# A change to a kernel

A Trainium2 kernel in raw Bass for eight cores. Each change is traced through the code before it is run; then its result is given, and at the end why.

## The inputs

From the reference program:

~~~python
D_MODEL = 1024
BATCH = 16
SEQ = 2048
DEPTH = 2
N_MIXERS = 2
N_HGRN_LAYERS = (DEPTH + N_MIXERS - 1) // N_MIXERS
N_CONV_LAYERS = DEPTH // N_MIXERS
MEM_LEN = 256
HGRN_HEADS = 8
HGRN_DIM = D_MODEL // HGRN_HEADS
HGRN_CHUNK = 64
CONV_WIDTH = 31
XATTN_HEADS = 4
XATTN_DIM = D_MODEL // XATTN_HEADS
D_FF = 2816
RMS_EPS = 1e-6
LN_EPS = 1e-5
kernel_name = "hgrn2_conformer_conv_interleaved_macaron_memxattn"
def setup_inputs(seed: int = 0) -> dict:
    key = jax.random.key(seed)
    ks = iter(jax.random.split(key, 40))
    D, F, L = D_MODEL, D_FF, DEPTH
    nA, nB = N_HGRN_LAYERS, N_CONV_LAYERS
    def w(shape, fan_in):
        return jax.random.normal(next(ks), shape, jnp.float32) * (fan_in ** -0.5)
    def gain(shape):
        return 1.0 + 0.02 * jax.random.normal(next(ks), shape, jnp.float32)
    def bias(shape):
        return 0.02 * jax.random.normal(next(ks), shape, jnp.float32)
    return {
        "x": jax.random.normal(next(ks), (BATCH, SEQ, D), jnp.float32),
        "mem": jax.random.normal(next(ks), (BATCH, MEM_LEN, D), jnp.float32),
        "ffn1_norm": gain((L, D)),
        "ffn1_w_in": w((L, D, 2 * F), D),
        "ffn1_w_out": w((L, F, D), F),
        "mix_norm": gain((L, D)),
        "hgrn_w_in": w((nA, D, 4 * D), D),
        "hgrn_head_norm": gain((nA, D)),
        "hgrn_w_out": w((nA, D, D), D),
        "hgrn_lb_logits": 0.1 * jax.random.normal(next(ks), (nA + 1, D), jnp.float32),
        "conv_w_in": w((nB, D, 2 * D), D),
        "conv_b_in": bias((nB, 2 * D)),
        "conv_dw": w((nB, CONV_WIDTH, D), CONV_WIDTH),
        "conv_dw_b": bias((nB, D)),
        "conv_ln_g": gain((nB, D)),
        "conv_ln_b": bias((nB, D)),
        "conv_w_out": w((nB, D, D), D),
        "conv_b_out": bias((nB, D)),
        "xattn_norm": gain((L, D)),
        "xattn_wq": w((L, D, D), D),
        "xattn_wkv": w((L, D, 2 * D), D),
        "xattn_wo": w((L, D, D), D),
        "ffn2_norm": gain((L, D)),
        "ffn2_w_in": w((L, D, 2 * F), D),
        "ffn2_w_out": w((L, F, D), F),
        "mem_norm": gain((D,)),
        "final_norm": gain((D,)),
    }
~~~

## The kernel

This version passes the check below. Parts that the changes do not touch are left out, as marked.

~~~python
import numpy as np
import concourse.bass as bass
import concourse.mybir as mybir
from concourse.bass_utils import run_bass_kernel_spmd
F32 = mybir.dt.float32
BF16 = mybir.dt.bfloat16
AF = mybir.ActivationFunctionType
ALU = mybir.AluOpType
D = 1024
KC = 8
FF = 2816
FC = 22
# ... lines 13 to 16 left out
RMS_EPS = 1e-6
# ... lines 18 to 22 left out
ENGS = ("pe", "act", "dve", "pool", "sp")
class Bank:
    __slots__ = ("vid", "i", "n", "lo")
    def __init__(self, vid, n, lo):
        self.vid = vid
        self.i = None
# ... lines 29 to 37 stand in the diff
    TBL_COST = 1300.0
    TBL_AGE = 6000.0
    TBL_LOOK = 1300.0
    def __init__(self):
        self.ops = []
        self.last_w = {}
# ... lines 44 to 46 left out
    def bank(self, n=1, lo=0):
# ... lines 48 to 50 left out
    def op(self, eng, fn, reads=(), writes=(), dma=False, d=None, nbytes=0, tbl=None, part=False, after=(), brk=False):
        idx = len(self.ops)
        deps = set(after)
        bank = None
        for k in reads:
            w = self.last_w.get(k)
            if w is not None:
                deps.add(w)
            if k[0] == "ps":
                bank = k[1]
                self.bank_ops.setdefault(bank, []).append(idx)
        for k in writes:
            w = self.last_w.get(k)
            if w is not None:
                deps.add(w)
            deps.update(self.readers.get(k, ()))
            if k[0] == "ps":
                bank = k[1]
# ... lines 69 to 77 stand in the diff
        for k in writes:
            self.last_w[k] = idx
            self.readers[k] = set()
        return idx
    def schedule(self):
        import heapq
        ops = self.ops
        node_of = [0] * len(ops)
        nodes = []
        cur_pe = None
        for i, o in enumerate(ops):
            if o["eng"] == "pe" and cur_pe is not None and o["bank"] == nodes[cur_pe]["bank"] and not o["brk"]:
                n = cur_pe
                nodes[n]["ops"].append(i)
            else:
                n = len(nodes)
                nodes.append(dict(eng=o["eng"], ops=[i], bank=o["bank"], pri=i, tbl=o["tbl"], load=None))
                if o["eng"] == "pe":
# ... lines 96 to 129 left out
        ready = {e: [] for e in ENGS}
# ... lines 131 to 139 left out
        while left:
# ... lines 141 to 152 left out
            while future[e] and future[e][0][0] <= t:
                _, ni = heapq.heappop(future[e])
# ... lines 155 to 159 left out
            if e == "act" and ready[e]:
                cand = sorted(ready[e])
                ok = [c for c in cand if nodes[c[1]]["tbl"] in (None, table)]
                first = cand[0]
# ... lines 164 to 222 left out
            end = tpick + dur
            tfree[e] = end
            if ops[n["ops"][0]]["dma"]:
                nb = ops[n["ops"][0]]["nbytes"]
                dma_free = max(dma_free, end) + nb / self.DMA_BW
                done = dma_free + self.DMA_LAT
            else:
                done = end + (self.PE_LAT if e == "pe" else self.XLAT)
            n["done"] = done
            n["sched"] = True
            n["start"] = tpick
            order[e].extend(n["ops"])
            left -= 1
            b = n["bank"]
            if b is not None:
                bank_left[b] -= 1
                if bank_left[b] == 0:
                    k = b.i
                    holders.discard(b)
                    for q in range(k, k + b.n):
                        phys[q]["busy"] = None
                        phys[q]["free"] = max(nodes[x]["done"] for x in bank_nodes[b])
                        phys[q]["prev"] = b
# ... lines 246 to 252 stand in the diff
            for q in prev:
                ops[nodes[ni]["ops"][0]]["deps"].update(self.bank_ops[q])
        for n in nodes:
            ops[n["ops"][0]]["load"] = n["load"]
        self.order = order
        self.span = max(n["done"] for n in nodes)
        self.nodes = nodes
        return order
    def emit(self, sems, dma_sems):
        ops = self.ops
        order = self.schedule()
        prev = None
        for i in order["pool"]:
            if not ops[i]["dma"]:
                if prev is not None and (ops[i]["part"] or ops[prev]["part"]):
                    ops[i]["deps"].add(prev)
# ... lines 269 to 299 left out
        for e in ENGS:
            for i in order[e]:
                o = ops[i]
                if o["dma"]:
# ... lines 304 to 307 left out
                    o["sem"] = ("dma", s)
                    o["val"] = slot_cnt[s]
                elif o["signal"]:
                    cnt[e] += 1
                    o["sem"] = ("eng", e)
# ... lines 313 to 316 left out
        def semobj(s):
            return dma_sems[s[1]] if s[0] == "dma" else sems[s[1]]
        def run(eng_name, eng):
            waited = {}
            for i in order[eng_name]:
# ... lines 322 to 334 left out
                for s, v in need.items():
                    if waited.get(s, 0) >= v:
                        continue
                    eng.wait_ge(semobj(s), v)
# ... lines 339 to 344 left out
            for i in order[eng_name]:
                o = ops[i]
                if o["dma"]:
                    s = o["sem"]
                    if waited.get(s, 0) < o["val"]:
                        eng.wait_ge(semobj(s), o["val"])
                        waited[s] = o["val"]
        return run
class ABuf:
    def __init__(self, arena, off_bytes, n, dtype):
        esz = 4 if dtype == F32 else 2
        assert off_bytes % 4 == 0
        nb = n * esz
        assert nb % 4 == 0
        self.off = off_bytes
        self.esz = esz
        self.n = n
        a = arena[:, off_bytes // 4:(off_bytes + nb) // 4]
        self.ap = a if dtype == F32 else a.bitcast(BF16)
        assert tuple(self.ap.shape) == (128, n), (self.ap.shape, n)
    def keys(self, lo=0, hi=None):
        hi = self.n if hi is None else hi
        b0 = self.off + lo * self.esz
        b1 = self.off + hi * self.esz
        return [("pg", i) for i in range(b0 // PG, (b1 - 1) // PG + 1)]
class Carver:
    def __init__(self, arena, nbytes):
        self.arena = arena
        self.nbytes = nbytes
        self.off = 0
    base = 0
    def reset(self):
        self.off = self.base
    def take(self, n, dtype):
        esz = 4 if dtype == F32 else 2
        nb = (n * esz + PG - 1) // PG * PG
        assert self.off + nb <= self.nbytes, ("arena overflow", self.off, nb, self.nbytes)
        b = ABuf(self.arena, self.off, n, dtype)
        self.off += nb
        return b
def build(T=2048, NSEQ=2, stages=None, dump=None):
    NT = T // 128
    NB = T // 512
# ... lines 388 to 413 left out
    HNT_B = KC * T * 2
    ARENA_B = HNT_B + 92 * 1024
    from contextlib import ExitStack
    es = ExitStack()
    with es:
        def sb(name, shape, dt):
            return es.enter_context(nc.sbuf_tensor(name, list(shape), dt))
        h = sb("h", [128, NT, D], F32)
        arena = sb("arena", [128, ARENA_B // 4], F32)
        gB = sb("gB", [128, 2, D], F32)
        hn_tok = sb("hn_tok", [128, 2, D], BF16)
        junk = sb("junk", [128, D], BF16)
        ident = sb("ident", [128, 128], BF16)
        ones = sb("ones", [128, 128], BF16)
        maskT = sb("maskT", [128, 128], BF16)
        stat = sb("stat", [128, 3, 32], F32)
# ... lines 430 to 433 left out
        mhalf = sb("mhalf", [128, 4], F32)
        ps = es.enter_context(nc.psum_tensor("ps", [128, 8, 512], F32))
# ... lines 436 to 438 left out
        P = Prog()
        CV = Carver(arena, ARENA_B)
        CV.base = HNT_B
        hnT_buf = ABuf(arena, 0, KC * T, BF16)
        hnT = hnT_buf.ap.rearrange("p (c t) -> p c t", t=T)
# ... lines 444 to 450 stand in the diff
            return [("ps", b)]
        def psb(b):
            return ps[:, b.i, :]
        def psb16(b):
            return ps[:, b.i, :].bitcast(BF16)
        def load_x_tile(sq, tt, after=()):
            return P.op("sp", lambda e: e.dma_start(out=h[:, tt, :], in_=x_d[sq, tt * 128:(tt + 1) * 128, :]), writes=[("h", tt)], dma=True, nbytes=1 << 19, after=after)
        P.op("pool", lambda e: e.memset(identf[:], 0.0), writes=identf_b.keys(), d=280)
        P.op("pool", lambda e: e.affine_select(out=identf[:], in_=identf[:], pattern=[[-1, 128]], compare_op=ALU.not_equal, fill=1.0, base=0, channel_multiplier=1), reads=identf_b.keys(), writes=identf_b.keys(), d=280)
        P.op("pool", lambda e: e.tensor_copy(out=ident[:], in_=identf[:]), reads=identf_b.keys(), writes=["ident"], d=280)
# ... lines 461 to 465 left out
        P.op("pool", lambda e: e.memset(mhalf[:], -0.5), writes=["mhalf"], d=100)
        def load_gain(slot, src, after=()):
            P.op("sp", lambda e: e.dma_start(out=gB[:, slot, :], in_=src.partition_broadcast(128)), writes=[("gB", slot)], dma=True, nbytes=1 << 19, after=after)
        gslot = [0]
        early = stages and stages[0] == "ffn1_0"
        x_at = [load_x_tile(0, 0)]
        if early:
            g_first = gslot[0] % 2
            gslot[0] += 1
# ... lines 475 to 484 stand in the diff
            load_gain(g, gain_src, after)
            return g
        def tile_rstd(tt):
            norm_stats(h[:, tt, :], tt, [("h", tt)])
            rstd_of(tt, 1, tt)
# ... lines 490 to 492 left out
        def norm_block(blk, g, skip_rstd=False):
            if not skip_rstd:
                block_rstd(blk)
            for tt in range(blk * 4, blk * 4 + 4):
                s = tt % 2
                P.op("dve", lambda e, tt=tt, s=s: e.scalar_tensor_tensor(out=hn_tok[:, s, :], in0=h[:, tt, :], scalar=stat[:, 2, tt:tt + 1], in1=gB[:, g, :], op0=ALU.mult, op1=ALU.mult),
                     reads=[("h", tt), ("rstd", tt), ("gB", g)], writes=[("hn_tok", s)], d=1280)
# ... lines 500 to 506 stand in the diff
                else:
                    fn = lambda e, tt=tt, b=b: e.tensor_copy(out=hnT[:, :, tt * 128:(tt + 1) * 128], in_=psb16(b).rearrange("p (c t) -> p c t", t=128))
                P.op(eng, fn, d=(1060 if eng == "act" else 700), reads=psk(b), writes=[k for c in range(KC) for k in hnT_buf.keys(c * T + tt * 128, c * T + (tt + 1) * 128)])
        fin_stage = [ABuf(arena, HNT_B + i * 4096, D, F32) for i in range(6)]
        def final_block(blk, g, sq_i):
            for tt in range(blk * 4, blk * 4 + 4):
                fs = fin_stage[tt % 3 + (3 if tt >= NT // 2 else 0)]
                tile_rstd(tt)
                P.op("dve", lambda e, tt=tt, fs=fs: e.scalar_tensor_tensor(out=fs.ap, in0=h[:, tt, :], scalar=stat[:, 2, tt:tt + 1], in1=gB[:, g, :], op0=ALU.mult, op1=ALU.mult),
                     reads=[("h", tt), ("rstd", tt), ("gB", g)], writes=fs.keys(), d=1280)
                P.op("sp", lambda e, tt=tt, fs=fs: e.dma_start(out=y_d[sq_i, tt * 128:(tt + 1) * 128, :], in_=fs.ap), reads=fs.keys(), writes=[("y", sq_i, tt)], dma=True, nbytes=1 << 19)
                if sq_i + 1 < NSEQ:
                    load_x_tile(sq_i + 1, tt)
        def hnT_keys(blk):
            if blk not in hk_cache:
                hk_cache[blk] = [k for c in range(KC) for k in hnT_buf.keys(c * T + blk * 512, c * T + (blk + 1) * 512)]
            return hk_cache[blk]
        hk_cache = {}
        def wload(dst_ap, src_ap, wkeys, after=()):
            return P.op("pool", lambda e: e.dma_start(out=dst_ap, in_=src_ap), writes=wkeys, dma=True, nbytes=int(np.prod(dst_ap.shape)) * 4, after=after)
# ... lines 527 to 529 left out
        SUPERS = [4, 4, 2, 4, 4, 4]
        class Ffn:
            def __init__(self, which, layer, ends=(False, False)):
# ... lines 533 to 542 left out
                for j, (k, p) in enumerate(order):
                    c0 = sum(SUPERS[:k])
# ... lines 545 to 568 left out
            def load_out(self, after=()):
# ... lines 570 to 573 left out
                return wload(self.wo[c % 4].ap, self.wout[self.seq[c]], self.wo[c % 4].keys(), after)
            def mix(self):
                c = self.mixed
                if c >= len(self.seq):
                    return
                self.mixed += 1
                u = self.wu[c % 4]
# ... lines 581 to 587 stand in the diff
            t0, t1 = 2 * p, 2 * p + 1
            tb = [(b.ap.rearrange("p (k n) -> p k n", n=512), b.keys()) for b in F.tb[p]]
            b11, b12, b21, b22 = x_half(0, t0), x_half(0, t1), x_half(1, t0), x_half(1, t1)
            for o, i0, i1 in ((tb[0], b12, b11), (b12, b22, b12), (tb[1], b22, tb[0]), (tb[2], b21, tb[1])):
                P.op("dve", lambda e, o=o, i0=i0, i1=i1: e.tensor_tensor(out=o[0], in0=i0[0], in1=i1[0], op=ALU.subtract), reads=i0[1] + i1[1], writes=o[1], d=1200)
        def emit_ffn(which, layer, hook, F=None):
            F = F or Ffn(which, layer, (which == 0 and layer == 0, which == 1 and layer == 1))
# ... lines 595 to 598 left out
            def blk_mm(bank, ui, slot, x, start):
                u = F.wu[ui]
                for k in range(4):
                    P.op("pe", lambda e, bank=bank, k=k: e.matmul(psb(bank), lhsT=u.ap[:, slot * 512 + k * 128:slot * 512 + (k + 1) * 128], rhs=x[0][:, k, :], start=(start and k == 0), stop=(k == 3), skip_group_check=not start),
                         reads=u.keys(slot * 512, (slot + 1) * 512) + x[1], writes=psk(bank), brk=(k == 0))
            def snap(bank, s):
                P.op("act", lambda e: e.activation(out=s.ap, in_=psb(bank), func=AF.Copy), reads=psk(bank), writes=s.keys())
            def add(bank, s, o):
                P.op("dve", lambda e: e.tensor_tensor(out=o.ap, in0=psb(bank), in1=s.ap, op=ALU.add), reads=psk(bank) + s.keys(), writes=o.keys())
# ... lines 608 to 627 left out
            def period(q, m):
# ... lines 629 to 636 left out
                if m:
                    add(m.E, m.snap[2], m.up)
                if q:
                    prod(q, 2, q.B, True)
                    add(q.B, q.snap[0], q.snap[0])
                    silu(q.snap[0], q.sg[0])
                    prod(q, 6, q.A, False)
                    snap(q.A, q.snap[1])
                if m:
                    prod(m, 4, m.A, False)
                    P.op("dve", lambda e: e.tensor_tensor(out=m.act.ap[:, 0:512], in0=psb(m.A), in1=m.sg[0].ap, op=ALU.mult), reads=psk(m.A) + m.sg[0].keys(), writes=m.act.keys(0, 512))
# ... lines 648 to 654 stand in the diff
                bo = P.bank()
                n = len(members)
                for j, (c, act) in enumerate(members):
                    wo = F.wo[c % 4]
                    P.op("pe", lambda e, j=j, wo=wo, act=act: e.matmul(psb(bo), lhsT=act.ap[:, t8 * 128:(t8 + 1) * 128], rhs=wo.ap[:, half * 512:(half + 1) * 512], start=(j == 0), stop=(j == n - 1)),
                         reads=act.keys(t8 * 128, (t8 + 1) * 128) + wo.keys(half * 512, (half + 1) * 512), writes=psk(bo))
                P.op("dve", lambda e: e.scalar_tensor_tensor(out=h[:, tt, half * 512:(half + 1) * 512], in0=psb(bo), scalar=0.5, in1=h[:, tt, half * 512:(half + 1) * 512], op0=ALU.mult, op1=ALU.add),
                     reads=psk(bo) + [("h", tt)], writes=[("h", tt)])
# ... lines 663 to 687 left out
            for i in range(len(sets) + 1):
# ... lines 689 to 700 left out
                if old is not None:
                    members.append((old.c, old.act))
                    if old.c == F.groups[old.g][1][-1]:
                        drain(len(todo))
                        assert F.oloaded > old.c
                        queue_out((old.p, members), old.g)
                        members = []
                old = q
            drain(len(todo))
        def emit_xattn(layer, hook):
            wq_d = xa_wq_d[layer]
            wkv_d = xa_wkv_d[layer]
# ... lines 713 to 724 stand in the diff
            wov = wo.ap.rearrange("p (f k n) -> p f k n", f=2, n=512)
            kTv = kT.ap.rearrange("p (c m) -> p c m", m=MEM)
            vv = vsb.ap.rearrange("p (t n) -> p t n", n=D)
            qTv = qT.ap.rearrange("p (c n) -> p c n", n=512)
            oTv = oT.ap.rearrange("p (c n) -> p c n", n=512)
# ... lines 730 to 735 left out
            for i in range(4):
                wv = wkv[i % 2].ap.rearrange("p (k n) -> p k n", n=512)
                if i < 2:
                    for c4 in range(4):
                        b = P.bank()
                        for k in range(KC):
                            P.op("pe", lambda e, b=b, k=k, c4=c4, wv=wv: e.matmul(ps[:, b.i, 0:MEM], lhsT=wv[:, k, c4 * 128:(c4 + 1) * 128], rhs=memnT[:, k, :], start=(k == 0), stop=(k == KC - 1)),
                                 reads=wkv[i % 2].keys() + ["memnT"], writes=psk(b), d=110)
                        P.op("act", lambda e, b=b, c=i * 4 + c4: e.activation(out=kTv[:, c, :], in_=ps[:, b.i, 0:MEM], func=AF.Copy, scale=float(256 ** -0.5)), reads=psk(b), writes=kT.keys())
# ... lines 745 to 777 left out
            for blk in range(NB):
# ... lines 779 to 807 left out
                if blk + 1 < NB:
# ... lines 809 to 817 left out
        def emit_conv(hook):
            NBK = T // 32
            RL = NBK + 2
            HB = NB // 2
            NEX = 4
            UPB = 4224
            EX = HNT_B
            SB = EX + 12288
# ... lines 826 to 833 stand in the diff
            uP = [at(UP + i * UPB, 32 * RL, BF16) for i in range(2)]
            ex = [at(EX + i, 8 * 2 * 128, BF16) for i in (0, 4096, 16384, 8192)]
            us = [at(US + i * 1024, 512, BF16) for i in range(3)]
            wi = [at(WI + i * 4096, 2 * KC * 128, BF16) for i in range(2)]
            sb4 = [(q.ap, q.keys()) for q in [at(SB + i * 1024, 512, BF16) for i in range(3)]] + [(junk[:, 0:512], ["junk"])]
            wout = [[at(p, 4 * 512, BF16) for p in pp] for pp in ((EX + 16384, UP), (WI + 4096,))]
            hF = ABuf(arena, 0, KC * T // 2, F32)
            hFv = hF.ap.rearrange("p (c t) -> p c t", t=T // 2)
            def hv(r, blk):
                return hFv[:, r:r + 2, blk * 256:(blk + 1) * 256], [k for q in (r, r + 1) for k in hF.keys(q * T // 2 + blk * 256, q * T // 2 + (blk + 1) * 256)]
            def pair(ap):
                return ap.rearrange("p (a n) -> p a n", n=256)
# ... lines 846 to 852 stand in the diff
                q = u2f(c, blk)
                return pair(q.ap), q.keys()
            def yv(c, blk):
                if in_hn(c, blk):
                    r = 2 * (7 - c)
                    return hnT[:, r, blk * 512:(blk + 1) * 512], hnT_buf.keys(r * T + blk * 512, r * T + (blk + 1) * 512)
                q = u2f(c, blk)
                return q.ap.bitcast(BF16)[:, 0:512], q.keys(0, 256)
            def lnbuf(r, hf):
                lo = hf * 512 if T // 2 > 512 else 0
                return hFv[:, r, lo:lo + 512], hF.keys(r * T // 2 + lo, r * T // 2 + lo + 512)
# ... lines 864 to 868 left out
            def bout_add(tt):
                P.op("pool", lambda e: e.tensor_tensor(out=h[:, tt, :], in0=h[:, tt, :], in1=gB[:, g, :], op=ALU.add), reads=[("h", tt), ("gB", g)], writes=[("h", tt)], d=2360)
# ... lines 871 to 886 left out
            for i in range(2):
                P.op("pool", lambda e, i=i: e.memset(uP[i].ap.rearrange("p (j b) -> p j b", b=RL)[:, :, 0:1], 0.0), writes=uP[i].keys() + [("upb", i, k) for k in range(NB)], d=130)
            def glu(c, blks):
                v = wi[c % 2].ap.rearrange("p (a k n) -> p a k n", a=2, n=128)
                upv = uP[c % 2].ap.rearrange("p (j b) -> p j b", b=RL)
                for blk in blks:
                    bg = P.bank()
                    ba = P.bank()
                    for (bb, a) in ((bg, 1), (ba, 0)):
                        for k in range(KC):
                            P.op("pe", lambda e, bb=bb, a=a, k=k, blk=blk: e.matmul(psb(bb), lhsT=v[:, a, k, :], rhs=hnT[:, k, blk * 512:(blk + 1) * 512], start=(k == 0), stop=(k == KC - 1)),
                                 reads=wi[c % 2].keys() + hnT_keys(blk), writes=psk(bb))
                    s = us[(c * NB + blk) % 3]
                    z = (c * NB + blk) % 2
                    P.op("act", lambda e, bg=bg, s=s: e.activation(out=s.ap, in_=psb(bg), func=AF.Sigmoid, bias=vecs[:, V_BG, c:c + 1]), reads=psk(bg) + [("vec", V_BG)], writes=s.keys(), tbl=SIGM, d=690)
                    P.op("dve", lambda e, ba=ba, s=s: e.scalar_tensor_tensor(out=s.ap, in0=psb(ba), scalar=vecs[:, V_BA, c:c + 1], in1=s.ap, op0=ALU.add, op1=ALU.mult),
# ... lines 903 to 909 stand in the diff
            def conv(c, blks):
                b = P.bank(n=4)
                up = uP[c % 2]
                lo, n = blks[0] * 16, len(blks) * 16
                for qd in range(4):
                    ea, ek = exq(c, qd)
                    ev = ea.rearrange("p (j w n) -> p j w n", w=2, n=128)
                    for jj in range(8):
                        j = qd * 8 + jj
                        for w in range(2):
                            pos = j * NBK % 512 + lo
                            cl[0] = P.op("pe", lambda e, jj=jj, j=j, w=w, ev=ev, pos=pos: e.matmul(ps[:, b.i + j * NBK // 512, pos:pos + n], lhsT=ev[:, jj, w, :], rhs=up.ap[:, j * RL + 1 - w + lo:j * RL + 1 - w + lo + n], start=(w == 0), stop=(w == 1)),
                                 reads=ek + up.keys() + [("upb", c % 2, k) for k in range(max(0, blks[0] - 1), blks[-1] + 1)], writes=psk(b), d=30, brk=(jj == 0 and w == 0), after=tuple(cl) if j + w == 0 and cl[0] else ())
# ... lines 923 to 926 left out
                def src():
                    return ps[:, b.i:b.i + 4, :].rearrange("p a n -> p (a n)")[:, 0:32 * NBK].rearrange("p (j b) -> p b j", b=NBK)
# ... lines 929 to 954 left out
            def ln(hf):
                r0, r1 = 32 * HALF[hf][0], 32 * (HALF[hf][-1] + 1)
                (m, mk), (v, vk) = lnbuf(6, hf), lnbuf(7, hf)
                P.op("act", lambda e: e.activation(out=m[r0:r1, :], in_=ps[r0:r1, bs.i, :], func=AF.Copy, scale=1.0 / D), reads=psk(bs), writes=mk)
                P.op("dve", lambda e: e.tensor_tensor(out=v[r0:r1, :], in0=m[r0:r1, :], in1=m[r0:r1, :], op=ALU.mult), reads=mk, writes=vk, d=600)
                P.op("dve", lambda e: e.scalar_tensor_tensor(out=v[r0:r1, :], in0=ps[r0:r1, bq.i, :], scalar=1.0 / D, in1=v[r0:r1, :], op0=ALU.mult, op1=ALU.subtract), reads=psk(bq) + vk, writes=vk)
                P.op("act", lambda e: e.activation(out=v[r0:r1, :], in_=v[r0:r1, :], func=AF.Ln, bias=LN_EPS), reads=vk, writes=vk, tbl=LNEXP)
                P.op("act", lambda e: e.activation(out=v[r0:r1, :], in_=v[r0:r1, :], func=AF.Exp, scale=-0.5), reads=vk, writes=vk, tbl=LNEXP)
            def outp(blk):
                (m, mk), (v, vk) = lnbuf(6, blk // HB), lnbuf(7, blk // HB)
                rows = slice(32 * blk, 32 * (blk + 1))
                bm = P.bank()
                br = P.bank()
                for sr, sk, bb in ((m, mk, bm), (v, vk, br)):
                    P.op("pe", lambda e, sr=sr, bb=bb: e.matmul(psb(bb), lhsT=avg32[rows, :].to_broadcast([32, 128]), rhs=sr[rows, :], start=True, stop=True), reads=sk + ["avg32"], writes=psk(bb), d=870)
                rB, rBk = hv(4, blk)
                P.op("act", lambda e: e.activation(out=rB, in_=pair(psb(br)), func=AF.Copy), reads=psk(br), writes=rBk)
                for c in range(KC):
                    n, nk = u2v(c, blk)
                    y, yk = yv(c, blk)
# ... lines 975 to 981 stand in the diff
                for half in range(2):
                    banks = [P.bank() for _ in range(4)]
                    steps = [(c, t4) for c in range(KC) for t4 in range(4)] if blk % HB == 0 else [(c, t4) for t4 in range(4) for c in range(KC)]
                    for c, t4 in steps:
                        y, yk = yv(c, blk)
                        w, wk = woutv[half][c // 4]
                        P.op("pe", lambda e, b=banks[t4], c=c, t4=t4, y=y, w=w: e.matmul(psb(b), lhsT=y[:, t4 * 128:(t4 + 1) * 128], rhs=w[:, c % 4 * 512:(c % 4 + 1) * 512], start=(c == 0), stop=(c == KC - 1)),
# ... lines 989 to 1012 left out
            for blk in range(1, NB):
                outp(blk)
                hook(blk - 1)
            hook(NB - 1)
        def emit_hgrn(hook, mid=None):
            CV.reset()
            HG = 4
# ... lines 1020 to 1026 stand in the diff
            P.op("pool", lambda e: e.memset(rmask.ap.rearrange("p (c t) -> p c t", t=128)[:, :, 0:1], 0.0), reads=rmask.keys(), writes=rmask.keys(), d=100)
            def load_head(hd):
                s = hd % 2
                v = wi[s].ap.rearrange("p (a k n) -> p a k n", a=4, n=128)
                for a in (1, 0, 3, 2):
                    wload(v[:, a], hg_win_d[hd][:, a * KC * 128:(a + 1) * KC * 128].rearrange("p (k n) -> p k n", n=128), wi[s].keys(a * KC * 128, (a + 1) * KC * 128))
            def load_wo(hd):
                wload(wo[hd % HG].ap, hg_wout_d[0][hd * 128:(hd + 1) * 128, :], wo[hd % HG].keys())
            def ch(buf):
                return buf.ap.rearrange("p (t n) -> p t n", n=128)
            def proj(i, hd, blk):
                u = i % 2
                s = hd % 2
                v = wi[s].ap.rearrange("p (a k n) -> p a k n", a=4, n=128)
                def grp(a):
                    bb = P.bank()
                    for k in range(KC):
                        P.op("pe", lambda e, bb=bb, a=a, k=k: e.matmul(psb(bb), lhsT=v[:, a, k, :], rhs=hnT[:, k, blk * 512:(blk + 1) * 512], start=(k == 0), stop=(k == KC - 1)),
                             reads=wi[s].keys(a * KC * 128, (a + 1) * KC * 128) + hnT_keys(blk), writes=psk(bb))
                    return bb
                bf = grp(1)
                P.op("act", lambda e: e.activation(out=TH[u].ap, in_=psb(bf), func=AF.Tanh, scale=-0.5), reads=psk(bf), writes=TH[u].keys(), tbl=SILU)
                bq = grp(0)
                P.op("act", lambda e: e.activation(out=SQ[u].ap, in_=psb(bq), func=AF.Silu), reads=psk(bq), writes=SQ[u].keys(), tbl=SILU)
                bgt = grp(3)
                P.op("act", lambda e: e.activation(out=gs[u].ap, in_=psb(bgt), func=AF.Silu), reads=psk(bgt), writes=gs[u].keys(), tbl=SILU)
                bv = P.bank()
# ... lines 1054 to 1060 stand in the diff
                P.op("act", lambda e: e.activation(out=LF[u].ap, in_=G[u].ap, func=AF.Exp), reads=G[u].keys(), writes=LF[u].keys(), tbl=LNEXP)
                P.op("act", lambda e: e.activation(out=G[u].ap, in_=G[u].ap, func=AF.Exp, scale=-1.0, bias=vecs[:, V_LHO, hd:hd + 1]), reads=G[u].keys() + [("vec", V_LHO)], writes=G[u].keys(), tbl=LNEXP, d=690)
                P.op("pool", lambda e: e.tensor_tensor(out=qg[u].ap, in0=SQ[u].ap, in1=LF[u].ap, op=ALU.mult), reads=SQ[u].keys() + LF[u].keys(), writes=qg[u].keys())
                P.op("dve", lambda e: e.scalar_tensor_tensor(out=kg[u].ap, in0=TH[u].ap, scalar=1.0, in1=G[u].ap, op0=ALU.add, op1=ALU.mult), reads=TH[u].keys() + G[u].keys(), writes=kg[u].keys(), d=820)
                P.op("pool", lambda e: e.tensor_copy(out=egl[:, i % 4, :], in_=LF[u].ap[:, 127::128]), reads=LF[u].keys(), writes=[("egl", i % 4)], d=200)
            def rec(i, hd, blk):
                u = i % 2
# ... lines 1068 to 1084 stand in the diff
                        P.op("dve", lambda e, c=c, cs=cs: e.tensor_copy(out=ch(W[u])[:, c, :], in_=ps[:, bds.i, cs]), reads=psk(bds), writes=W[u].keys(0, 128), d=290)
                        continue
                    pw, pc, pe_ = (W[1 - u], 3, (i - 1) % 4) if c == 0 else (W[u], c - 1, i % 4)
                    P.op("dve", lambda e, c=c, cs=cs, pw=pw, pc=pc, pe_=pe_: e.scalar_tensor_tensor(out=ch(W[u])[:, c, :], in0=ch(pw)[:, pc, :], scalar=egl[:, pe_, pc:pc + 1], in1=ps[:, bds.i, cs], op0=ALU.mult, op1=ALU.add),
                         reads=psk(bds) + pw.keys(pc * 128, (pc + 1) * 128) + [("egl", pe_)], writes=W[u].keys(c * 128, (c + 1) * 128), d=350)
                P.op("pool", lambda e: e.tensor_tensor(out=ch(Sb[u]), in0=ch(W[u]), in1=egl[:, i % 4, :, None].to_broadcast([128, 4, 128]), op=ALU.mult), reads=W[u].keys() + [("egl", i % 4)], writes=Sb[u].keys())
                bo = P.bank()
# ... lines 1092 to 1102 stand in the diff
                P.op("act", lambda e: e.activation(out=rsB[u].ap, in_=psb(bs), func=AF.Ln, bias=RMS_EPS, scale=1.0 / 128), reads=psk(bs), writes=rsB[u].keys(), tbl=LNEXP, d=690)
                P.op("act", lambda e: e.activation(out=rsB[u].ap, in_=rsB[u].ap, func=AF.Exp, scale=-0.5), reads=rsB[u].keys(), writes=rsB[u].keys(), tbl=LNEXP)
                P.op("dve", lambda e: e.scalar_tensor_tensor(out=rsB[u].ap, in0=psb(bo), scalar=vecs[:, V_HN, hd:hd + 1], in1=rsB[u].ap, op0=ALU.mult, op1=ALU.mult), reads=psk(bo) + rsB[u].keys() + [("vec", V_HN)], writes=rsB[u].keys(), d=710)
                ot = ogT[hd % HG][blk]
                P.op("pool", lambda e: e.tensor_tensor(out=ot.ap, in0=rsB[u].ap, in1=gs[u].ap, op=ALU.mult), reads=rsB[u].keys() + gs[u].keys(), writes=ot.keys())
            def outp(hd, blk):
                for t4 in range(4):
                    tt = blk * 4 + t4
                    for half in range(2):
                        b = P.bank()
                        for q in range(HG):
                            P.op("pe", lambda e, b=b, t4=t4, half=half, q=q: e.matmul(psb(b), lhsT=ogT[q][blk].ap[:, t4 * 128:(t4 + 1) * 128], rhs=wo[q].ap[:, half * 512:(half + 1) * 512], start=(q == 0), stop=(q == HG - 1)),
                                 reads=ogT[q][blk].keys() + wo[q].keys(), writes=psk(b))
# ... lines 1116 to 1118 left out
            units = [(hd, blk) for hd in range(KC) for blk in range(NB)]
# ... lines 1120 to 1137 left out
        def emit_mem(sq_i):
            g = gslot[0] % 2
            load_gain(g, mem_norm_d)
            P.op("sp", lambda e: e.dma_start(out=memt[:], in_=mem_d[sq_i].rearrange("(t p) d -> p t d", p=128)), writes=memt_buf.keys(), dma=True, nbytes=1 << 20)
            for mt in range(2):
                norm_stats(memt[:, mt, :], 16 + mt, memt_buf.keys())
            rstd_of(16, 2, "m")
            for mt in range(2):
                s = mt % 2
                P.op("dve", lambda e, mt=mt, s=s: e.scalar_tensor_tensor(out=hn_tok[:, s, :], in0=memt[:, mt, :], scalar=stat[:, 2, 16 + mt:17 + mt], in1=gB[:, g, :], op0=ALU.mult, op1=ALU.mult),
                     reads=memt_buf.keys() + [("rstd", "m"), ("gB", g)], writes=[("hn_tok", s)], d=1280)
# ... lines 1149 to 1155 stand in the diff
        if early:
            first_ffn = Ffn(0, 0, (True, False))
            w0 = first_ffn.load((x_at[2],))
            w1 = first_ffn.load((x_at[5],))
            w2 = first_ffn.load((x_at[7],))
            w3 = first_ffn.load((w1,))
# ... lines 1162 to 1165 left out
        P.op("sp", lambda e: e.dma_start(out=vecs[:, 0:8, :], in_=vec_d.rearrange("p (v c) -> p v c", c=8)), writes=[("vec", v) for v in range(8)], dma=True, nbytes=1 << 15, after=(w2,) if early else ())
        P.op("dve", lambda e: e.tensor_tensor(out=vecs[:, V_LB, :], in0=vecs[:, V_L0, :], in1=vecs[:, V_L1, :], op=ALU.subtract), reads=[("vec", V_L0), ("vec", V_L1)], writes=[("vec", V_LB)])
        P.op("act", lambda e: e.activation(out=vecs[:, V_LB, :], in_=vecs[:, V_LB, :], func=AF.Sigmoid), reads=[("vec", V_LB)], writes=[("vec", V_LB)], tbl=SIGM)
        P.op("dve", lambda e: e.tensor_scalar(out=vecs[:, V_NHO, :], in0=vecs[:, V_LB, :], scalar1=0.5, scalar2=-0.5, op0=ALU.mult, op1=ALU.add), reads=[("vec", V_LB)], writes=[("vec", V_NHO)], d=100)
        P.op("dve", lambda e: e.tensor_scalar(out=vecs[:, V_MID, :], in0=vecs[:, V_LB, :], scalar1=0.5, scalar2=0.5, op0=ALU.mult, op1=ALU.add), reads=[("vec", V_LB)], writes=[("vec", V_MID)], d=100)
# ... lines 1171 to 1219 left out
        def _(e):
            run("sp", e)
        @block.scalar
        def _(e):
            run("act", e)
        @block.vector
        def _(e):
            run("dve", e)
        @block.gpsimd
        def _(e):
            run("pool", e)
        @block.tensor
        def _(e):
# ... lines 1233 to 1270 left out
def kernel(**inputs):
    arrs = host_inputs(inputs)
    B, T, _ = arrs["x"].shape
# ... lines 1274 to 1283 left out
~~~

## The check

Each version is built for the chip and then run in the instruction-level simulator with its race detector on. The run must end, and the outputs must be finite and agree with the reference within bounds. A version can fail by a data race, a semaphore race, a deadlock, NaN or inf, wrong values, a read of memory that it has not written, or a refusal by the build. The simulator fills memory that was never written with NaN and refuses most reads of bytes that still belong to an earlier tile.

## Change 1, to the kernel above

~~~diff
--- before.py
+++ after.py
@@ -29,9 +29,10 @@
         self.n = n
         self.lo = lo
 class Prog:
-    XLAT = 200.0
+    XLAT = 195.0
+    OVERLAP = 95.0
     PE_LAT = 260.0
-    DMA_LAT = 2200.0
+    DMA_LAT = 1600.0
     DMA_BW = 285.0
     NBANK = 8
     MAX_HOLD = 4
@@ -69,9 +70,11 @@
                 self.bank_ops.setdefault(bank, []).append(idx)
         deps.discard(idx)
         if d is None:
-            d = {"pe": 216.0, "act": 600.0, "dve": 710.0, "pool": 1270.0, "sp": 60.0}[eng]
+            d = {"pe": 216.0, "act": 597.0, "dve": 690.0, "pool": 1270.0, "sp": 60.0}[eng]
             if dma and eng == "pool":
-                d = 950.0
+                d = 550.0
+        if eng == "act" or eng == "dve":
+            d -= self.OVERLAP
         self.ops.append(dict(eng=eng, fn=fn, deps=deps, dma=dma, signal=False, d=d, bank=bank, nbytes=nbytes, tbl=tbl, part=part, brk=brk))
         for k in reads:
             self.readers.setdefault(k, set()).add(idx)
@@ -246,7 +249,7 @@
             for s in n["succ"]:
                 m = nodes[s]
                 m["ndep"] -= 1
-                m["ready"] = max(m["ready"], done if m["eng"] != e or ops[n["ops"][0]]["dma"] else (end if e == "pe" else done - 100.0))
+                m["ready"] = max(m["ready"], done if m["eng"] != e or ops[n["ops"][0]]["dma"] else (end if e == "pe" else done))
                 if m["ndep"] == 0:
                     heapq.heappush(future[m["eng"]], (m["ready"], s))
         for ni, prev in self.extra.items():
@@ -444,7 +447,7 @@
         identf_b = ABuf(arena, ARENA_B - 16384, 128, F32)
         onesf_b = ABuf(arena, ARENA_B - 16384 + 512, 128, F32)
         identf, onesf = identf_b.ap, onesf_b.ap
-        memt_buf = ABuf(arena, ARENA_B - 8192, 2 * D, F32)
+        memt_buf = ABuf(arena, HNT_B + 57344 if T == 2048 else ARENA_B - 8192, 2 * D, F32)
         memt = memt_buf.ap.rearrange("p (t d) -> p t d", d=D)
         V_L0, V_L1, V_HN, V_BA, V_BG, V_DWB, V_LNG, V_LNB, V_LB, V_NHO, V_MID, V_LHO = range(12)
         def psk(b):
@@ -475,10 +478,10 @@
             load_gain(g_first, ffn_norm_d[0][0])
         x_at += [load_x_tile(0, tt) for tt in range(1, min(8, NT))]
         def norm_stats(src_tile_ap, col, rkeys):
-            P.op("act", lambda e: e.activation(out=junk[:], in_=src_tile_ap, func=AF.Square, accum_out=stat[:, 0, col:col + 1]), reads=rkeys, writes=[("ss", col), "junk"], d=1250)
+            P.op("act", lambda e: e.activation(out=junk[:], in_=src_tile_ap, func=AF.Square, accum_out=stat[:, 0, col:col + 1]), reads=rkeys, writes=[("ss", col), "junk"], d=1235)
         def rstd_of(c0, n, key):
-            P.op("pool", lambda e: e.tensor_scalar(out=stat[:, 1, c0:c0 + n], in0=stat[:, 0, c0:c0 + n], scalar1=1.0 / D, scalar2=RMS_EPS, op0=ALU.mult, op1=ALU.add), reads=[("ss", c) for c in range(c0, c0 + n)], writes=[("sd", key)], d=200)
-            P.op("pool", lambda e: e.tensor_tensor(out=stat[:, 2, c0:c0 + n], in0=stat[:, 1, c0:c0 + n], in1=mhalf[:, 0:n], op=ALU.pow), reads=[("sd", key), "mhalf"], writes=[("rstd", key)], d=800)
+            P.op("pool", lambda e: e.tensor_scalar(out=stat[:, 1, c0:c0 + n], in0=stat[:, 0, c0:c0 + n], scalar1=1.0 / D, scalar2=RMS_EPS, op0=ALU.mult, op1=ALU.add), reads=[("ss", c) for c in range(c0, c0 + n)], writes=[("sd", key)], d=280)
+            P.op("pool", lambda e: e.tensor_tensor(out=stat[:, 2, c0:c0 + n], in0=stat[:, 1, c0:c0 + n], in1=mhalf[:, 0:n], op=ALU.pow), reads=[("sd", key), "mhalf"], writes=[("rstd", key)], d=640)
         def begin_norm(gain_src, after=()):
             g = gslot[0] % 2
             gslot[0] += 1
@@ -500,7 +503,7 @@
                 b = P.bank()
                 for c in range(KC):
                     P.op("pe", lambda e, c=c, s=s, b=b: e.transpose(out=psb16(b)[:, c * 128:(c + 1) * 128], in_=hn_tok[:, s, c * 128:(c + 1) * 128], identity=ident[:]),
-                         reads=[("hn_tok", s), "ident"], writes=psk(b), d=61)
+                         reads=[("hn_tok", s), "ident"], writes=psk(b), d=56)
                 eng = "act" if tt % 2 == 0 else "dve"
                 if eng == "act":
                     fn = lambda e, tt=tt, b=b: e.activation(out=hnT[:, :, tt * 128:(tt + 1) * 128], in_=psb16(b).rearrange("p (c t) -> p c t", t=128), func=AF.Copy)
@@ -581,7 +584,7 @@
                 def q(i):
                     return u.ap[:, i * 512:(i + 1) * 512], u.keys(i * 512, (i + 1) * 512)
                 for o, i0, i1, op in ((4, 3, 2, ALU.add), (5, 4, 0, ALU.subtract), (3, 0, 3, ALU.subtract), (6, 1, 5, ALU.subtract)):
-                    P.op("dve", lambda e, o=o, i0=i0, i1=i1, op=op: e.tensor_tensor(out=q(o)[0], in0=q(i0)[0], in1=q(i1)[0], op=op), reads=q(i0)[1] + q(i1)[1], writes=q(o)[1], d=350)
+                    P.op("dve", lambda e, o=o, i0=i0, i1=i1, op=op: e.tensor_tensor(out=q(o)[0], in0=q(i0)[0], in1=q(i1)[0], op=op), reads=q(i0)[1] + q(i1)[1], writes=q(o)[1], d=425)
         def x_half(kh, blk):
             return hnT[:, kh * 4:(kh + 1) * 4, blk * 512:(blk + 1) * 512], [k for c in range(kh * 4, kh * 4 + 4) for k in hnT_buf.keys(c * T + blk * 512, c * T + (blk + 1) * 512)]
         def mix_x(F, p):
@@ -648,7 +651,7 @@
                     prod(m, 3, m.E, False)
                     add(m.E, m.snap[1], m.snap[1])
                     silu(m.snap[1], m.sg[1])
-                    P.op("dve", lambda e: e.tensor_tensor(out=m.act.ap[:, 512:1024], in0=m.up.ap, in1=m.sg[1].ap, op=ALU.mult), reads=m.up.keys() + m.sg[1].keys(), writes=m.act.keys(512, 1024), d=350)
+                    P.op("dve", lambda e: e.tensor_tensor(out=m.act.ap[:, 512:1024], in0=m.up.ap, in1=m.sg[1].ap, op=ALU.mult), reads=m.up.keys() + m.sg[1].keys(), writes=m.act.keys(512, 1024), d=425)
             def outtile(grp, t8, half):
                 p, members = grp
                 tt = p * 8 + t8
@@ -713,12 +716,12 @@
             wo_d = xa_wo_d[layer]
             CV.reset()
             wkv = [CV.take(KC * 512, BF16) for _ in range(2)]
+            wo = CV.take(KC * D, BF16)
+            oT = CV.take(KC * 512, BF16)
             wq = CV.take(KC * D, BF16)
-            wo = CV.take(KC * D, BF16)
             kT = CV.take(KC * MEM, BF16)
             vsb = CV.take(2 * D, BF16)
             qT = CV.take(KC * 512, BF16)
-            oT = CV.take(KC * 512, BF16)
             expT = [CV.take(2 * 512, BF16) for _ in range(2)]
             rB = [CV.take(512, F32) for _ in range(2)]
             wqv = wq.ap.rearrange("p (f k n) -> p f k n", f=2, n=512)
@@ -826,8 +829,9 @@
             WI = EX + 20480
             US = WI + 8192
             UP = US + 3072
-            U2 = UP + 2 * UPB
-            U6 = U2 + 6 * 8192
+            U2 = HNT_B + 40960
+            assert UP + 2 * UPB <= U2
+            U6 = U2 + 6 * NB * 2048
             assert U6 + 4096 <= ARENA_B
             def at(pos, n, dt):
                 return ABuf(arena, pos, n, dt)
@@ -846,7 +850,7 @@
             def in_hn(c, blk):
                 return c == 7 or (c == 6 and blk < HB)
             def u2f(c, blk):
-                return at(U2 + c * 8192 + blk * 2048 if c < 6 else U6 + (blk - HB) * 2048, 512, F32)
+                return at(U2 + (blk * 6 + c) * 2048 if c < 6 else U6 + (blk - HB) * 2048, 512, F32)
             def u2v(c, blk):
                 if in_hn(c, blk):
                     return hv(2 * (7 - c), blk)
@@ -903,7 +907,7 @@
                          reads=psk(ba) + s.keys() + [("vec", V_BA)], writes=s.keys(), d=750)
                     P.op("dve", lambda e, s=s, z=z: e.transpose(out=hn_tok[:, z, 0:512], in_=s.ap), reads=s.keys(), writes=[("hn_tok", z)], d=710)
                     P.op("act", lambda e, blk=blk, z=z: e.activation(out=upv[:, :, 1 + blk * 16:1 + (blk + 1) * 16], in_=hn_tok[:, z, 0:512].rearrange("p (b n) -> p n b", n=32), func=AF.Copy),
-                         reads=[("hn_tok", z)], writes=[("upb", c % 2, blk)], d=720)
+                         reads=[("hn_tok", z)], writes=[("upb", c % 2, blk)], d=1060)
             bs = P.bank(lo=4)
             bq = P.bank(lo=4)
             cl = [None]
@@ -975,7 +979,7 @@
                     P.op("dve", lambda e, c=c, n=n: e.scalar_tensor_tensor(out=n, in0=n, scalar=vecs[:, V_DWB, c:c + 1], in1=pair(psb(bm)), op0=ALU.add, op1=ALU.subtract),
                          reads=nk + psk(bm) + [("vec", V_DWB)], writes=nk, d=750)
                     if blk % HB == 0 and c % 2 == 0:
-                        P.op("dve", lambda e, n=n: e.tensor_tensor(out=n, in0=n, in1=rB, op=ALU.mult), reads=nk + rBk, writes=nk, d=700)
+                        P.op("dve", lambda e, n=n: e.tensor_tensor(out=n, in0=n, in1=pair(psb(br)), op=ALU.mult), reads=nk + psk(br) + rBk, writes=nk, d=710)
                     else:
                         P.op("pool", lambda e, n=n: e.tensor_tensor(out=n, in0=n, in1=rB, op=ALU.mult), reads=nk + rBk, writes=nk, d=1300)
                     P.op("act", lambda e, c=c, n=n, y=y: e.activation(out=pair(y), in_=n, func=AF.Silu, scale=vecs[:, V_LNG, c:c + 1], bias=vecs[:, V_LNB, c:c + 1]), reads=nk + [("vec", V_LNG), ("vec", V_LNB)], writes=nk + yk, tbl=SILU, d=800)
@@ -1020,7 +1024,11 @@
             wi = [CV.take(KC * 512, BF16) for _ in range(2)]
             wo = [CV.take(D, BF16) for _ in range(HG)]
             ogT = [[CV.take(512, BF16) for _ in range(NB)] for _ in range(HG)]
-            SQ, TH, LF, G, W, rsB = [[CV.take(512, F32) for _ in range(2)] for _ in range(6)]
+            SQ, TH, LF, G = [[CV.take(512, F32) for _ in range(2)] for _ in range(4)]
+            if T == 2048:
+                assert CV.off == HNT_B + 57344
+                CV.take(2048, F32)
+            W, rsB = [[CV.take(512, F32) for _ in range(2)] for _ in range(2)]
             gs, qg, kg, vt, scT, kgt, Sb, sqo = [[CV.take(512, BF16) for _ in range(2)] for _ in range(8)]
             rmask = CV.take(512, F32)
             P.op("pool", lambda e: e.memset(rmask.ap, 1.0), writes=rmask.keys(), d=500)
@@ -1054,7 +1062,7 @@
                 for t4 in range(4):
                     for k in range(KC):
                         P.op("pe", lambda e, t4=t4, k=k: e.matmul(ps[:, bv.i, t4 * 128:(t4 + 1) * 128], lhsT=hnT[:, k, blk * 512 + t4 * 128:blk * 512 + (t4 + 1) * 128], rhs=v[:, 2, k, :], start=(k == 0), stop=(k == KC - 1)),
-                             reads=wi[s].keys(2 * KC * 128, 3 * KC * 128) + hnT_keys(blk), writes=psk(bv), d=61)
+                             reads=wi[s].keys(2 * KC * 128, 3 * KC * 128) + hnT_keys(blk), writes=psk(bv), d=56)
                 P.op("dve", lambda e: e.tensor_copy(out=vt[u].ap, in_=psb(bv)), reads=psk(bv), writes=vt[u].keys())
                 P.op("act", lambda e: e.activation(out=LF[u].ap, in_=TH[u].ap, func=AF.Ln, scale=vecs[:, V_NHO, hd:hd + 1], bias=vecs[:, V_MID, hd:hd + 1]), reads=TH[u].keys() + [("vec", V_NHO), ("vec", V_MID)], writes=LF[u].keys(), tbl=LNEXP, d=800)
                 P.op("dve", lambda e: e.tensor_tensor_scan(out=G[u].ap, data0=rmask.ap, data1=LF[u].ap, initial=0.0, op0=ALU.mult, op1=ALU.add), reads=LF[u].keys() + rmask.keys(), writes=G[u].keys(), d=1260)
@@ -1068,17 +1076,17 @@
                 bkt = P.bank()
                 for c in range(4):
                     cs = slice(c * 128, (c + 1) * 128)
-                    P.op("pe", lambda e, cs=cs: e.transpose(out=psb16(bkt)[:, cs], in_=kg[u].ap[:, cs], identity=ident[:]), reads=kg[u].keys() + ["ident"], writes=psk(bkt), d=61)
+                    P.op("pe", lambda e, cs=cs: e.transpose(out=psb16(bkt)[:, cs], in_=kg[u].ap[:, cs], identity=ident[:]), reads=kg[u].keys() + ["ident"], writes=psk(bkt), d=56)
                 P.op("act", lambda e: e.activation(out=kgt[u].ap, in_=psb16(bkt)[:, 0:512], func=AF.Copy), reads=psk(bkt), writes=kgt[u].keys())
                 bsc = P.bank()
                 for c in range(4):
                     cs = slice(c * 128, (c + 1) * 128)
-                    P.op("pe", lambda e, cs=cs: e.matmul(ps[:, bsc.i, cs], lhsT=kg[u].ap[:, cs], rhs=qg[u].ap[:, cs], start=True, stop=True), reads=kg[u].keys() + qg[u].keys(), writes=psk(bsc), d=61)
+                    P.op("pe", lambda e, cs=cs: e.matmul(ps[:, bsc.i, cs], lhsT=kg[u].ap[:, cs], rhs=qg[u].ap[:, cs], start=True, stop=True), reads=kg[u].keys() + qg[u].keys(), writes=psk(bsc), d=56)
                 P.op("dve", lambda e: e.tensor_tensor(out=ch(scT[u]), in0=ps[:, bsc.i, :].rearrange("p (t n) -> p t n", n=128), in1=maskT[:, None, :].to_broadcast([128, 4, 128]), op=ALU.mult), reads=psk(bsc) + ["maskT"], writes=scT[u].keys())
                 bds = P.bank()
                 for c in range(4):
                     cs = slice(c * 128, (c + 1) * 128)
-                    P.op("pe", lambda e, c=c, cs=cs: e.matmul(ps[:, bds.i, cs], lhsT=kgt[u].ap[:, cs], rhs=ch(vt[u])[:, c, :], start=True, stop=True), reads=kgt[u].keys() + vt[u].keys(), writes=psk(bds), d=61)
+                    P.op("pe", lambda e, c=c, cs=cs: e.matmul(ps[:, bds.i, cs], lhsT=kgt[u].ap[:, cs], rhs=ch(vt[u])[:, c, :], start=True, stop=True), reads=kgt[u].keys() + vt[u].keys(), writes=psk(bds), d=56)
                 for c in range(4):
                     cs = slice(c * 128, (c + 1) * 128)
                     if blk == 0 and c == 0:
@@ -1092,11 +1100,11 @@
                 for c in range(4):
                     cs = slice(c * 128, (c + 1) * 128)
                     first = blk == 0 and c == 0
-                    P.op("pe", lambda e, c=c, cs=cs, first=first: e.matmul(ps[:, bo.i, cs], lhsT=ch(vt[u])[:, c, :], rhs=scT[u].ap[:, cs], start=True, stop=first), reads=vt[u].keys() + scT[u].keys(), writes=psk(bo), d=61)
+                    P.op("pe", lambda e, c=c, cs=cs, first=first: e.matmul(ps[:, bo.i, cs], lhsT=ch(vt[u])[:, c, :], rhs=scT[u].ap[:, cs], start=True, stop=first), reads=vt[u].keys() + scT[u].keys(), writes=psk(bo), d=56)
                     if first:
                         continue
                     sp_, sc_ = (Sb[1 - u], 3) if c == 0 else (Sb[u], c - 1)
-                    P.op("pe", lambda e, cs=cs, sp_=sp_, sc_=sc_: e.matmul(ps[:, bo.i, cs], lhsT=ch(sp_)[:, sc_, :], rhs=qg[u].ap[:, cs], start=False, stop=True), reads=sp_.keys() + qg[u].keys(), writes=psk(bo), d=61)
+                    P.op("pe", lambda e, cs=cs, sp_=sp_, sc_=sc_: e.matmul(ps[:, bo.i, cs], lhsT=ch(sp_)[:, sc_, :], rhs=qg[u].ap[:, cs], start=False, stop=True), reads=sp_.keys() + qg[u].keys(), writes=psk(bo), d=56)
                 P.op("act", lambda e: e.activation(out=sqo[u].ap, in_=psb(bo), func=AF.Square), reads=psk(bo), writes=sqo[u].keys())
                 bs = P.bank()
                 P.op("pe", lambda e: e.matmul(psb(bs), lhsT=ones[:], rhs=sqo[u].ap, start=True, stop=True), reads=sqo[u].keys() + ["ones"], writes=psk(bs))
@@ -1149,7 +1157,7 @@
                 b = P.bank()
                 for c in range(KC):
                     P.op("pe", lambda e, c=c, s=s, b=b: e.transpose(out=psb16(b)[:, c * 128:(c + 1) * 128], in_=hn_tok[:, s, c * 128:(c + 1) * 128], identity=ident[:]),
-                         reads=[("hn_tok", s), "ident"], writes=psk(b), d=61)
+                         reads=[("hn_tok", s), "ident"], writes=psk(b), d=56)
                 P.op("dve", lambda e, mt=mt, b=b: e.tensor_copy(out=memnT[:, :, mt * 128:(mt + 1) * 128], in_=psb16(b).rearrange("p (c t) -> p c t", t=128)), reads=psk(b), writes=["memnT"])
         first_ffn = None
         w0 = 0
~~~

### Trace

1. Hunks in diff order.
- `XLAT`, new `OVERLAP`, `DMA_LAT`, default `d`, `d -= self.OVERLAP`: cost model of `schedule`.
- `m["ready"]`: `done` replaces `done - 100.0`.
- `memt_buf`: moves to `HNT_B + 57344` at T = 2048.
- `d=` values in `norm_stats`, `rstd_of`, transposes, `mix`, `period`, `glu`, `proj`, `rec`, `emit_mem`.
- `emit_xattn`: carve order becomes wkv, wo, oT, wq, kT, vsb, qT.
- `emit_conv`: `U2`, `U6`, a new assert, `u2f` goes block-major.
- conv `outp`: the VectorE multiply reads `psb(br)` in place of `rB`.
- `emit_hgrn`: an assert on `CV.off`, an 8192-byte gap before `W`, `rsB`.

2. Cost model. `deps` come from `last_w`, `readers` and `after`, not from `d`. `emit` takes the scheduled order and waits with `eng.wait_ge(semobj(s), v)`, so timings alter order and physical bank choice only. A reused bank gets `deps.update(self.bank_ops[q])` from its previous holder. The smallest printed act or dve duration is `d=100`, which becomes 5, still positive. The lines that fill `need` and assign banks (322–334, 164–222) are left out.

3. Arena numbers. HNT_B = 8·2048·2 = 32768; ARENA_B = 32768 + 94208 = 126976. All offsets below are relative to HNT_B, with limit 94208. The SBUF allocation itself does not change. `PG` is left out.

4. hgrn assert. wi 2·8192 = 16384; wo 4·2048 gives 24576; ogT 16·1024 gives 40960; SQ, TH, LF, G 8·2048 gives 57344. That equals the asserted 57344 for any PG dividing 1024. With PG = 2048 the old carve would be 16384 + 8192 + 32768 + 24576 + 32768 + 2048 = 116736 > 94208, which the passing kernel's overflow assert excludes. After the assert: gap to 65536, W and rsB 8192 to 73728, sixteen bf16 buffers 16384 to 90112, rmask 2048 to 92160 ≤ 94208. It fits with 2048 bytes spare; a further `take` in lines 1068 onward is not printed.

5. xattn carve. wkv 0–16384, wo to 32768, oT to 40960, wq to 57344, kT to 61440, vsb to 65536, qT to 73728, expT to 77824, rB to 81920. The total is unchanged. The views `wqv`, `wov`, `oTv` are built by name, so the reorder follows them.

6. `memt_buf` at 57344–65536. It covers the hgrn gap and, in xattn, `kT` and `vsb`. Can the memory tokens be overwritten before use? `emit_mem` writes them with `writes=memt_buf.keys()` and, in the same function, reads them in `norm_stats(memt[:, mt, :], 16 + mt, memt_buf.keys())` and the scaling op. The keys are `("pg", i)` by byte address, so any later writer of `kT` or `vsb` picks up these readers through `deps.update(self.readers.get(k, ()))`. The DMA in turn waits for earlier readers of those pages. Damage needs a call of `emit_mem` in program order between another buffer's write and read. `emit_hgrn(hook, mid=None)` with its gap leaves those bytes free inside hgrn. The call sites and the FFN carve are left out. `fin_stage` ends at 24576, clear of the range; `identf` sits at 77824.

7. conv layout. WI = 20480, US = 28672, UP = 31744, UP + 2·4224 = 40192 ≤ 40960, so the assert holds. U6 = 40960 + 6·4·2048 = 90112. U6 + 4096 = 94208, equal to the limit, and `<=` admits it. `u2f`: (c 0, blk 0) at 40960; (5, 0) at 51200; (0, 1) at 53248; (2, 2) at 69632; (5, 3) at 88064, ending at 90112. For c = 6 with HB = 2: blk 2 at 90112, blk 3 at 92160, ending at 94208. The slots are disjoint, and `u2v` and `yv` both go through `u2f`. The writer of u2 sits in lines 929–954, left out; a writer that spanned two blocks from one address would matter, and nothing printed does so. `wout` at UP spans 31744–35840, below U2.

8. New operand `pair(psb(br))`. in0 `n` is SBUF fp32, in1 is PSUM fp32, both shaped [128, 2, 256]. The Trainium skill, "PSUM — Partial Sum Buffer", limits a VectorE instruction to one PSUM tensor input; this has one. Only the `dve` branch changes; the pool branch keeps `rB` in SBUF. The writer is the matmul with `writes=psk(bb)` for `br`, `start=True, stop=True`, covering the whole bank. `rB` is a plain Copy of that bank, so the values are identical.

9. Bank collision on `br`? Two engines now read it: the ScalarE Copy and VectorE. The same skill page warns that ScalarE and VectorE reads of one bank and quadrant collide, reads against reads included. The key `psk(br)` alone does not order two readers. The new op keeps `rBk` in `reads=nk + psk(br) + rBk`, and the Copy declares `writes=rBk`, so `last_w` makes every such multiply depend on the Copy. The Copy is the only ScalarE access to `br`. For blk 0 and 2, c = 0, 2, 4, 6, all four multiplies therefore follow it.

10. Does `op` record the bank? With reads `nk + psk(br) + rBk`, only `psk(br)` has `k[0] == "ps"`, so `bank = br` and the op joins `bank_ops[br]`. `br` is released after its last multiply, and the next holder depends on all of them.

11. Longer hold and deadlock in the schedule. Take blk 0. `bm` is held until the subtract of c = 7; `br` now until the multiply of c = 6, which needs only the subtract of c = 6 (bank `bm`) and the Copy. The output `banks` wait on `y` from the Silu, which follows those multiplies. Neither bm nor br depends on the four output banks for release. At blk 0, `bs` and `bq` may still be held for `ln(1)`: 2 + 2 + 4 = 8 = NBANK. `MAX_HOLD = 4` is applied in unprinted lines. Output matmuls become ready only after c = 0's Silu, when bm and br are already placed, so br always finishes and frees a bank.

12. Neighbours on VectorE. The preceding subtract writes `nk` and the multiply reads `nk`, a dependency recorded in `deps` as it was before the change. The following Silu reads `nk` and depends on the multiply.

13. Weighing. Both new asserts and both space limits hold in bytes, address-based page keys follow every moved buffer, and timings change only order and physical bank choice. The riskiest new access is the VectorE read of `psb(br)` beside the ScalarE Copy, closed by `rBk` in `reads=nk + psk(br) + rBk`. Residual risk lies in unprinted lines: the u2 writer, the `emit_mem` call site and bank assignment under the new order. The forecast is a pass.

Verdict before the run: it passes the check (chance of passing: 82 in 100).

### Result

The version passed the check. It also gave the right result on a Trainium2 chip.

## Why change 1 passed

A near version failed with a data race:

~~~text
PsumBankConflict: PSUM bank conflict (core 0): DVE READ(ps) and the earlier Activation READ(ps) both use PSUM bank 1, partitions 0-31, and nothing orders them: the earlier instruction is Activation instruction #1349 and engine DVE is only synchronized with Activation instructions through #1348.
Prior Instruction I-3401 : ACT Activation out=[dt.float32@arena_set+4096:[[31744, 128], [1024, 2], [1, 256]]] in=[dt.float32@ps_set+512:[[4096, 128], [1, 512]], 0, 1, 0] func=ActivationFunctionType.Copy  update:S[s_act]++1
[cut]
~~~

From that version to this one:

~~~diff
--- before.py
+++ after.py
@@ -980,5 +980,5 @@
                          reads=nk + psk(bm) + [("vec", V_DWB)], writes=nk, d=750)
                     if blk % HB == 0 and c % 2 == 0:
-                        P.op("dve", lambda e, n=n: e.tensor_tensor(out=n, in0=n, in1=pair(psb(br)), op=ALU.mult), reads=nk + psk(br), writes=nk, d=710)
+                        P.op("dve", lambda e, n=n: e.tensor_tensor(out=n, in0=n, in1=pair(psb(br)), op=ALU.mult), reads=nk + psk(br) + rBk, writes=nk, d=710)
                     else:
                         P.op("pool", lambda e, n=n: e.tensor_tensor(out=n, in0=n, in1=rB, op=ALU.mult), reads=nk + rBk, writes=nk, d=1300)
~~~

The riskiest edit is in the conv `outp`, where the VectorE multiply now takes `in1=pair(psb(br))` while ScalarE still copies the same bank with `activation(out=rB, in_=pair(psb(br)), func=AF.Copy)`. The Trainium skill, "PSUM — Partial Sum Buffer", states that two engines on one bank and quadrant collide, reads against reads included.

The rule that decides it comes from the code: `op` makes a read depend only on `last_w` of its keys, so two readers of `psk(br)` are both ordered after the matmul and not after each other. The Copy declares `writes=rBk`, and the multiply keeps `rBk` in `reads=nk + psk(br) + rBk` although it no longer reads `rB`. That key makes VectorE wait for the Copy.

The near version has `reads=nk + psk(br)` and loses that edge. Its message names a VectorE read and an Activation read of bank 1, with VectorE synchronized through #1348 while the Copy is #1349. I-3401 writes at offset 4096 with `[1024, 2], [1, 256]`, which is `hv(4, 0)`: row 4 of `hFv`, 4·1024, block 0. The VectorE partner is cut from the message; it is likely the multiply. Message and skill page agree. Before the change the multiply read `rB` in SBUF and declared `rBk`, so `br` had one reader.

The trace in hindsight. Step 9 decided it: it saw that `psk(br)` does not order two readers and that `rBk` ties the multiplies for blk 0 and 2, c = 0, 2, 4, 6, to the Copy. The sums of steps 4, 5 and 7 recount: 57344, 92160, 81920, 40192, 90112, 94208. Steps 2, 4, 6, 7 and 11 rested on left-out lines: `PG`, the `need` fill, the `emit_mem` call site, the u2 writer and the use of `MAX_HOLD`. The passing check and the correct chip run settle those doubts for this version.

To carry over. When an operand moves from an SBUF copy to the PSUM bank it was copied from, and a second engine still reads that bank, check that a declared key orders the two readers. In a tracker that links reads only to the last writer, the bank's own key does not.
